# A change to a kernel

A Trainium2 kernel in raw Bass for eight cores. Each change is traced through the code before it is run; then its result is given, and at the end why.

## The inputs

From the reference program:

~~~python
D_MODEL = 1024
BATCH = 4
SEQ = 4096
DEPTH = 1
GRID_W = 64
NA_HEADS = 8
NA_HEAD_DIM = 64
NA_WIDTH = NA_HEADS * NA_HEAD_DIM
NA_WIN_ROWS = 8
NA_WIN_COLS = 16
F_GROUPS = 4
F_GROUP_DIM = 128
F_WIDTH = F_GROUPS * F_GROUP_DIM
MEM_TOKENS = 256
MEM_HEADS = 4
MEM_HEAD_DIM = 128
MEM_WIDTH = MEM_HEADS * MEM_HEAD_DIM
N_BRANCHES = 3
D_FF = 4 * D_MODEL
IN_WIDTH = 3 * NA_WIDTH + F_WIDTH + MEM_WIDTH + N_BRANCHES * D_MODEL
EPS = 1e-6
NEG_INF = -1e30
def setup_inputs(seed: int = 0) -> dict:
    key = jax.random.key(seed)
    ks = jax.random.split(key, 20)
    f32 = jnp.float32
    def w(k, shape, fan_in):
        return jax.random.normal(k, shape, f32) * (fan_in ** -0.5)
    def gain(k, n):
        return 1.0 + 0.02 * jax.random.normal(k, (n,), f32)
    return {
        "x": jax.random.normal(ks[0], (BATCH, SEQ, D_MODEL), f32),
        "mem": jax.random.normal(ks[1], (BATCH, MEM_TOKENS, D_MODEL), f32),
        "norm1_g": gain(ks[2], D_MODEL),
        "w_in": w(ks[3], (D_MODEL, IN_WIDTH), D_MODEL),
        "b_gate": 0.01 * jax.random.normal(ks[4], (N_BRANCHES * D_MODEL,), f32),
        "na_q_g": gain(ks[5], NA_HEAD_DIM),
        "na_k_g": gain(ks[6], NA_HEAD_DIM),
        "na_rpb": 0.1 * jax.random.normal(ks[7], (NA_HEADS, 2 * NA_WIN_ROWS - 1, 2 * NA_WIN_COLS - 1), f32),
        "w_na_o": w(ks[8], (NA_WIDTH, D_MODEL), NA_WIDTH),
        "w_f": w(ks[9], (F_WIDTH, D_MODEL), F_WIDTH),
        "mem_norm_g": gain(ks[10], D_MODEL),
        "w_mem_kv": w(ks[11], (D_MODEL, 2 * MEM_WIDTH), D_MODEL),
        "mem_q_g": gain(ks[12], MEM_HEAD_DIM),
        "mem_k_g": gain(ks[13], MEM_HEAD_DIM),
        "w_mem_o": w(ks[14], (MEM_WIDTH, D_MODEL), MEM_WIDTH),
        "w_out": w(ks[15], (D_MODEL, D_MODEL), D_MODEL),
        "norm2_g": gain(ks[16], D_MODEL),
        "w_ff1": w(ks[17], (D_MODEL, D_FF), D_MODEL),
        "w_ff2": w(ks[18], (D_FF, D_MODEL), D_FF),
    }
~~~

## The kernel

This version passes the check below. Parts that the changes do not touch are left out, as marked.

~~~python
from contextlib import ExitStack
import numpy as np
import ml_dtypes
import concourse.bass as bass
import concourse.mybir as mybir
from concourse.bass_utils import run_bass_kernel_spmd
F32 = mybir.dt.float32
BF16 = mybir.dt.bfloat16
AF = mybir.ActivationFunctionType
ALU = mybir.AluOpType
EPS = 1e-6
NEG = -1e30
D = 1024
# ... lines 14 to 21 left out
V_G1, V_G2, V_GM, V_BG, V_QG, V_KG, V_MQG, V_MKG = 0, 8, 16, 24, 48, 49, 50, 51
NVEC = 64
NBLK = 17
MEM_BLK = 5
def _mixed(*lists):
    return [it for its in zip(*lists) for it in its]
def _tb(kind, tb):
    return [(kind, tb, hp) for hp in range(4)]
def _vt(t0, n=4):
    return [("v", t, 0) for t in range(t0, t0 + n)]
ITEMS = (_vt(0) + _tb("k", 0) + _tb("q", 0) + _mixed(_vt(4), _tb("k", 1), _tb("q", 1))
# ... lines 33 to 35 left out
NORMED = [i for i, it in enumerate(ITEMS) if it[0] in ("k", "q", "mk")]
UNIT = {i: u for u, i in enumerate(NORMED)}
# ... lines 38 to 44 stand in the diff
def item_cols(it):
    return 256 if it[0] == "mk" or (it[0] == "k" and it[1] == 4) else 512
def blocks_needed(it):
    kind, a, b = it
    if kind in ("mk", "mv"):
        return MEM_BLK + 1
    last = a // 2 if kind == "v" else min(2 * a + 1, 8)
    return (last if last < MEM_BLK else last + 1) + 1
SB = [0]
for _n in range(64):
    SB.append(SB[-1] + (na_band(_n % 16)[1] + 1) // 2)
SCORE_BANKS, OUT_BANKS = (0, 1, 2, 7), (3, 4)
# ... lines 57 to 59 left out
KT_OFF, VA_OFF, QT_OFF = R1_OFF, R1_OFF + 9216, R1_OFF + 18576
KM_OFF, VM_OFF = R1_OFF + 26768, R1_OFF + 27792
W0 = R1_OFF + 28816
ARENA = W0 + 43008
def build():
    nc = bass.Bass("TRN2", target_bir_lowering=False)
    def dram(n, s, d, kind="ExternalInput"):
        return nc.dram_tensor(n, s, d, kind=kind).ap()
    xt_d = dram("xT", [16, 128, 2048], F32)
    memt_d = dram("memT", [128, 2048], F32)
    wqkv_d = dram("w_qkv", [3, 128, 8, 512], F32)
    wu_d = dram("w_u", [128, 8, 512], F32)
    wmq_d = dram("w_mq", [128, 8, 512], F32)
# ... lines 73 to 88 left out
    with st:
        def sb(n, s, d):
            return st.enter_context(nc.sbuf_tensor(n, s, d))
        def sem(n):
            return st.enter_context(nc.semaphore(n))
# ... lines 94 to 96 left out
        def regf(off, n):
            return ar[:, off:off + 2 * n].bitcast(F32)
        cst = sb("cst", [128, 4, 128], BF16)
        vec = sb("vec", [128, NVEC], F32)
# ... lines 101 to 103 left out
        ps = [st.enter_context(nc.psum_tensor("ps%d" % i, [128, 512], F32)) for i in range(8)]
        psb = [p[:].bitcast(BF16) for p in ps]
        ident, blk64, ones, row_dft = cst[:, 0, :], cst[:, 1, :], cst[:, 2, :], cst[:, 3, :]
        HT = reg(HT_OFF, 32768).rearrange("p (k t) -> p k t", k=8)
        KT = reg(KT_OFF, 9216).rearrange("p (h t) -> p h t", h=4)
        Va = reg(VA_OFF, NFR * 520).rearrange("p (f h e) -> p f h e", f=NFR, h=8)
        QT = reg(QT_OFF, 8192).rearrange("p (h t) -> p h t", h=4)
        kmT = reg(KM_OFF, 1024).rearrange("p (h t) -> p h t", h=4)
        vm = reg(VM_OFF, 1024).rearrange("p (c d) -> p c d", c=2)
# ... lines 113 to 119 left out
        wqkv = [reg(W0 + 30720 + 4096 * i, 4096).rearrange("p (k c) -> p k c", k=8) for i in range(3)]
# ... lines 121 to 127 left out
        nab = [reg(o, 3328).rearrange("p (c q) -> p c q", c=26) for o in (W0 + 26624, W0 + 15616)]
# ... lines 129 to 133 left out
        wmq = reg(QT_OFF, 4096).rearrange("p (k c) -> p k c", k=8)
        mtq = [regf(QT_OFF + 4096 + 1024 * i, 512) for i in range(3)]
        omT = reg(W0 + 8192, 8192).rearrange("p (k t) -> p k t", k=4)
        mqb = [reg(W0 + 24576 + 512 * i, 512) for i in range(2)]
        pt = [reg(W0 + 25600 + 512 * i, 512) for i in range(4)]
        msq = [reg(W0 + 27648 + 512 * i, 512) for i in range(2)]
        mtf = [regf(W0 + 28672 + 1024 * i, 512) for i in range(4)]
        Z = reg(W0 + 16384, 8192).rearrange("p (m t) -> p m t", m=4)
# ... lines 142 to 144 left out
        Wf2 = reg(R1_OFF + 8192, 4096).rearrange("p (m c) -> p m c", m=4)
        wf = reg(R1_OFF + 12288, 4096).rearrange("p (g c) -> p g c", g=4)
        cwf = reg(R1_OFF + 16384, 11 * 128).rearrange("p (n c) -> p n c", n=11)
        wout = reg(R1_OFF + 12288, 8192).rearrange("p (k c) -> p k c", k=8)
        tmpf = [regf(R1_OFF + 20480 + 1024 * i, 512) for i in range(6)]
        mT = upper
        x1 = [regf(W0 + 8192 * ((tb + 3) % 4), 4096).rearrange("p (k t) -> p k t", k=8) for tb in range(4)]
        nsq = [reg(R1_OFF + 8192 + 512 * i, 512) for i in range(4)]
        nrs = [regf(R1_OFF + 10240 + 1024 * i, 512) for i in range(2)]
        h2T = HT[:, :, 0:2048]
        ffw = [W0 + 32768, R1_OFF]
# ... lines 156 to 167 stand in the diff
        p_it, v_it = sem("p_it"), sem("v_it")
        f_sq, f_s, f_ln, f_ex = sem("f_sq"), sem("f_s"), sem("f_ln"), sem("f_ex")
        v_wu, g_qz, v_qz = sem("v_wu"), sem("g_qz"), sem("v_qz")
        d_nab, a_nab = [sem("d_nab%d" % i) for i in range(2)], sem("a_nab")
        p_s, a_e, v_pm, p_o = sem("p_s"), sem("a_e"), sem("v_pm"), sem("p_o")
        v_r, v_on, p_ot, a_ot = sem("v_r"), sem("v_on"), sem("p_ot"), sem("a_ot")
        p_u, v_u, p_x, a_x = sem("p_u"), sem("v_u"), sem("p_x"), sem("a_x")
        d_xo = [sem("d_xo%d" % i) for i in range(4)]
        d_xt, d_tab, p_z, az, vz = sem("d_xt"), sem("d_tab"), sem("p_z"), sem("a_z"), sem("v_z")
        d_wmq, p_mq, v_mq = sem("d_wmq"), sem("p_mq"), sem("v_mq")
# ... lines 178 to 184 stand in the diff
        p_x1, v_x1 = sem("p_x1"), sem("v_x1")
        n_sq, n_s, n_ln, n_rs, v_ht = sem("n_sq"), sem("n_s"), sem("n_ln"), sem("n_rs"), sem("v_ht")
        d_w1, d_w2 = [sem("d_w1_%d" % i) for i in range(2)], [sem("d_w2_%d" % i) for i in range(2)]
# ... lines 188 to 193 stand in the diff
                e.wait_ge(az, 2 * b + (1 if i == 0 else 2))
            else:
                e.wait_ge(vz, 3 * b + i)
        def sync_prog(e):
            e.dma_start(out=cst[:], in_=cst_d).then_inc(d_cst, 16)
# ... lines 199 to 211 stand in the diff
                e.wait_ge(a_x, i + 1)
                for c2 in range(2):
# ... lines 214 to 220 left out
            e.dma_start(out=cwf, in_=cwf_d).then_inc(d_cwf, 16)
# ... lines 222 to 229 left out
            for i in range(32):
                tb, d = i // 8, i % 8
                if d % 2 == 1 and i < 30:
                    e.wait_ge(v_f2, 7 * 32 + i + 1)
                    e.dma_start(out=y[tb, :, d - 1:d + 1, :], in_=x1[tb][:, d - 1:d + 1, :]).then_inc(d_y, 16)
                elif i >= 30:
                    e.wait_ge(v_f2, 7 * 32 + i + 1)
# ... lines 237 to 248 stand in the diff
            e.wait_ge(v_wu, 4)
            e.dma_start(out=wuf, in_=wu_d[:, 4:8, :]).then_inc(d_wu, 16)
            e.wait_ge(v_wu, 8)
            e.dma_start(out=nab[0], in_=nab_d[0]).then_inc(d_nab[0], 16)
# ... lines 253 to 256 left out
            for hp in range(1, 4):
                if hp == 1:
                    e.wait_ge(v_it, len(ITEMS))
                    e.wait_ge(v_h, 8 * NBLK)
# ... lines 261 to 269 stand in the diff
                e.dma_start(out=wg[dc], in_=wg_d[dc]).then_inc(d_wg[dc], 16)
            for i in range(16):
                e.wait_ge(m_cp, i + 1)
                if i >= 2:
                    e.wait_ge(m_s, i - 1)
                e.tensor_tensor(out=msq[i % 2], in0=mtq[i % 3], in1=mtq[i % 3], op=ALU.mult).then_inc(m_sq, 1)
# ... lines 276 to 278 left out
            e.wait_ge(p_wf, 8)
# ... lines 280 to 292 left out
        def wait_bank_read(e, g):
            grp, i = g // 48, g % 48
            if i < 16:
                e.wait_ge(a_rl, 16 * grp + i + 1)
# ... lines 297 to 303 stand in the diff
            def token_sums(n):
                out = ps[7][:, (n % 2) * 256:(n % 2) * 256 + 256]
# ... lines 306 to 311 left out
                for k in range(8):
                    if n == 0 and k == 4:
                        e.wait_ge(a_sq, 2)
                    ins = e.matmul(out, lhsT=ones, rhs=sq[n % 2][:, k * 256:(k + 1) * 256], start=(k == 0), stop=(k == 7))
                ins.then_inc(p_ss, 1)
            def head_sums(i):
                u, n = UNIT[i], item_cols(ITEMS[i])
                if u >= 2:
                    e.wait_ge(f_ln, u - 1)
                e.wait_ge(f_sq, u + 1)
                mat = ones if ITEMS[i][0] == "mk" else blk64
# ... lines 323 to 330 stand in the diff
                    e.wait_ge(v_h, 8 * blocks_needed(it))
# ... lines 332 to 341 stand in the diff
                        ins = e.matmul(out, lhsT=wkv[:, k, b * 128:(b + 1) * 128], rhs=hm[:, k, :], start=(k == 0), stop=(k == 7))
                    elif kind == "mv":
# ... lines 344 to 350 stand in the diff
            for i in range(len(ITEMS)):
                project(i)
                if i - 1 in UNIT:
                    head_sums(i - 1)
                if i in SUMS_AFTER:
                    token_sums(SUMS_AFTER[i])
            head_sums(len(ITEMS) - 1)
            def fourier_in(i, half):
                if half == 0 and i >= 2:
                    e.wait_ge(a_x, i - 1)
                for k in range(4 * half, 4 * half + 4):
                    ins = e.matmul(ps[5 + i % 2][:], lhsT=HT[:, k, i:4096:32], rhs=wu[:, k, :], start=(k == 0), stop=(k == 7))
# ... lines 363 to 367 left out
            def scores(n):
                hp, tl = n // 16, n % 16
# ... lines 370 to 372 left out
                for j in range(nb):
# ... lines 374 to 377 left out
                    ins = e.matmul(ps[SCORE_BANKS[use % 4]][:, (j % 2) * 256:(j % 2) * 256 + 256], lhsT=KT[:, hp, f * 128:(f + 1) * 128],
# ... lines 379 to 381 left out
            def outputs(n):
                hp, tl, par = n // 16, n % 16, n % 2
# ... lines 384 to 387 left out
                for hh in range(2):
                    for j in range(nb):
                        ins = e.matmul(ps[OUT_BANKS[par]][:, hh * 65:(hh + 1) * 65], lhsT=PTm[n % 3][:, j * 256 + hh * 128:j * 256 + (hh + 1) * 128],
                                       rhs=Va[:, b0 + j, 2 * hp + hh, :], start=(j == 0), stop=(j == nb - 1))
                ins.then_inc(p_o, 1)
            def turn_outputs(n):
                par = n % 2
                e.wait_ge(v_on, n + 1)
# ... lines 396 to 409 stand in the diff
            fourier_in(0, 0)
            fourier_in(0, 1)
            e.wait_ge(v_it, len(ITEMS))
            e.wait_ge(a_ln, NBLK)
            for s in range(68):
                if s < 64:
                    scores(s)
                if 2 <= s < 66:
# ... lines 418 to 441 stand in the diff
                        e.wait_ge(m_ln, u - 1)
                    e.wait_ge(m_sq, u + 1)
                    e.matmul(ps[(2, 7)[u % 2]][:], lhsT=ones, rhs=msq[u % 2], start=True, stop=True).then_inc(m_s, 1)
                if i >= 2:
                    if m >= 1:
                        e.wait_ge(v_mo, m)
# ... lines 448 to 504 stand in the diff
                            else:
                                att = oT if br == 0 else omT
                                ins = e.matmul(py[:], lhsT=wos[s][:, br // 2, k, :], rhs=att[:, k, tsl], start=(k == 0), stop=(k == 3))
                        ins.then_inc(p_y, 1)
            def norm_sums(w):
                tb, d = w // 8, w % 8
                if d == 0 and tb >= 2:
                    e.wait_ge(n_ln, tb - 1)
                elif w == 0:
                    e.wait_ge(a_g, 96)
# ... lines 515 to 521 stand in the diff
                if d == 0:
                    e.wait_ge(v_m, 5 * (29 + tb))
                if w >= 6:
                    e.wait_ge(v_x1, w - 5)
                elif w % 2 == 0:
                    e.wait_ge(a_g, 93 + w // 2)
# ... lines 528 to 534 stand in the diff
            for grp in range(8):
                s = grp % 2
                e.wait_ge(d_w1[s], 16 * (grp // 2 + 1))
                for i in range(16):
# ... lines 539 to 550 left out
                    for k in range(8):
                        ins = e.matmul(ff_bank(g)[:], lhsT=w1s[s][:, k, fc * 128:(fc + 1) * 128], rhs=h2T[:, k, tb * 512:(tb + 1) * 512], start=(k == 0), stop=(k == 7))
# ... lines 553 to 565 left out
        def scalar_prog(e):
            def token_squares(n):
                if n == 0:
                    e.wait_ge(d_xa, 16)
                    e.activation(out=sq[0][:, 0:1024], in_=xb[0][:, 0:1024], func=AF.Square).then_inc(a_sq, 1)
                    e.wait_ge(d_x[0], 16)
                    e.activation(out=sq[0][:, 1024:2048], in_=xb[0][:, 1024:2048], func=AF.Square).then_inc(a_sq, 1)
                    return
                e.wait_ge(d_x[n % 3], 16 * (n // 3 + 1))
                if n >= 2:
                    e.wait_ge(p_ss, n - 1)
                e.activation(out=sq[n % 2], in_=xb[n % 3], func=AF.Square).then_inc(a_sq, 1)
            def token_rstd(n):
                e.wait_ge(p_ss, n + 1)
                if n >= 2:
                    e.wait_ge(v_h, 8 * (n - 1))
                r = rs[n % 2]
                e.activation(out=r, in_=ps[7][:, (n % 2) * 256:(n % 2) * 256 + 256], func=AF.Ln, scale=1.0 / D, bias=EPS).then_inc(a_ln, 1)
                e.wait_ge(a_ln, n + 1)
                e.activation(out=r, in_=r, func=AF.Exp, scale=-0.5).then_inc(a_rs, 1)
            def head_squares(i):
# ... lines 587 to 590 left out
                e.activation(out=hsq[u % 2][:, :n], in_=ps[i % 5][:, :n], func=AF.Square).then_inc(f_sq, 1)
            def head_rstd(i):
                u, n = UNIT[i], item_cols(ITEMS[i])
# ... lines 594 to 596 left out
                if u >= 2:
                    e.wait_ge(v_it, NORMED[u - 2] + 1)
# ... lines 599 to 606 stand in the diff
                    head_squares(i)
# ... lines 608 to 622 stand in the diff
                    hp, tl, par = n // 16, n % 16, n % 2
                    e.wait_ge(p_ot, n + 1)
                    e.activation(out=oT[:, hp, tl * 128:(tl + 1) * 128], in_=psb[OUT_BANKS[par]][:, 512:640], func=AF.Copy).then_inc(a_ot, 1)
                if s < 64:
# ... lines 627 to 630 left out
                    for bi in range((nb + 1) // 2):
                        use = SB[n] + bi
                        ncol = min(512, (nb - 2 * bi) * 256)
                        e.wait_ge(p_s, use + 1)
                        e.activation(out=PTr[par][:, bi * 512:bi * 512 + ncol], in_=ps[SCORE_BANKS[use % 4]][:, 0:ncol], func=AF.Exp).then_inc(a_e, 1)
                if s % 2 == 1 and s // 2 < 32:
                    i = s // 2
                    e.wait_ge(p_x, i + 1)
# ... lines 639 to 646 stand in the diff
                    if m >= 2:
# ... lines 648 to 654 stand in the diff
                        e.wait_ge(v_mq, u - 1)
                    e.wait_ge(m_s, u + 1)
                    e.activation(out=t1, in_=ps[(2, 7)[u % 2]][:], func=AF.Ln, scale=1.0 / 128, bias=EPS).then_inc(m_ln, 1)
                    e.wait_ge(m_ln, u + 1)
                    e.activation(out=t1, in_=t1, func=AF.Exp, scale=-0.5).then_inc(m_ex, 1)
                if i >= 2:
                    t = mtf[2 + m % 2]
# ... lines 662 to 695 stand in the diff
                tb, d = w // 8, w % 8
                e.wait_ge(v_x1, w + 1)
                if w >= 4:
                    e.wait_ge(n_s, w - 3)
                e.activation(out=nsq[w % 4], in_=x1[tb][:, d, :], func=AF.Square).then_inc(n_sq, 1)
# ... lines 701 to 717 left out
        def column_copies(op, b, m, bank, np_, kw):
            pr = slice(0, np_ if np_ else 128)
            src = bank[pr, :].rearrange("p (w j) -> p w j", j=16)
            dst = Z[pr, m, :].rearrange("p (w c) -> p w c", c=64)
            if b:
                up = 57 - 8 * b
                for lo in (0, 8):
                    d0 = 8 * b if lo == 0 else up
                    yield op(out=dst[:, :, d0:d0 + 8], in_=src[:, :, lo:lo + 8], **kw)
                return
            yield op(out=dst[:, :, 0:8], in_=src[:, :, 0:8], **kw)
            yield op(out=dst[:, :, 57:64], in_=src[:, :, 8:15], **kw)
            yield op(out=dst[:, :, 32:33], in_=src[:, :, 15:16], **kw)
        def vector_prog(e):
            def token_scale(n):
# ... lines 733 to 735 left out
                for k in range(8):
                    dst = hm[:, k, :] if n == MEM_BLK else HT[:, k, 256 * b:256 * b + 256]
                    e.scalar_tensor_tensor(out=dst, in0=xb[n % 3][:, k * 256:(k + 1) * 256], scalar=vec[:, gcol + k:gcol + k + 1],
                                           in1=rs[n % 2], op0=ALU.mult, op1=ALU.mult).then_inc(v_h, 1)
            def take(i):
                kind, a, b = it = ITEMS[i]
# ... lines 742 to 747 left out
                if kind == "mv":
                    e.wait_ge(p_it, i + 1)
                    e.tensor_copy(out=vm[:, a, :], in_=src).then_inc(v_it, 1)
# ... lines 751 to 753 left out
                if kind == "mk":
                    dst, gain = kmT[:, b, :], vec[:, V_MKG:V_MKG + 1]
                elif kind == "k":
# ... lines 757 to 762 stand in the diff
            e.tensor_scalar(out=vec2[:, 0:1], in0=vec[:, V_QG:V_QG + 1], scalar1=0.125, scalar2=None, op0=ALU.mult).then_inc(v_vec2, 1)
            e.tensor_scalar(out=vec2[:, 1:2], in0=vec[:, V_MQG:V_MQG + 1], scalar1=float(128 ** -0.5), scalar2=None, op0=ALU.mult).then_inc(v_vec2, 1)
            e.wait_ge(v_vec2, 2)
            e.wait_ge(v_one, 1)
            def fold_wu(half):
                e.wait_ge(d_wu, 16 * (half + 1))
                w = wu[:, 4 * half:4 * half + 4, :]
                A, B = wuf[:, :, 0:256], wuf[:, :, 256:512]
                A4, B4 = A.rearrange("p k (g i) -> p k g i", g=4), B.rearrange("p k (g i) -> p k g i", g=4)
                e.tensor_tensor(out=w[:, :, 0:256], in0=A, in1=B, op=ALU.add).then_inc(v_wu, 1)
                e.tensor_tensor(out=w[:, :, 260:512].rearrange("p k (g i) -> p k g i", g=4), in0=A4[:, :, :, 1:64], in1=B4[:, :, :, 1:64], op=ALU.subtract).then_inc(v_wu, 1)
                e.wait_ge(v_wu, 4 * half + 1)
                e.tensor_copy(out=w[:, :, 0:256:64], in_=A[:, :, 0:256:64]).then_inc(v_wu, 1)
                e.tensor_copy(out=w[:, :, 256:260], in_=B[:, :, 0:256:64]).then_inc(v_wu, 1)
# ... lines 777 to 782 stand in the diff
                    take(i - 1)
                if i not in UNIT:
# ... lines 785 to 790 stand in the diff
                    e.wait_ge(g_qz, 1)
# ... lines 792 to 794 left out
            for s in range(67):
# ... lines 796 to 801 left out
                if s >= 3:
                    n = s - 3
                    par = n % 2
                    pov = ps[OUT_BANKS[par]][:, 0:130].rearrange("p (h e) -> p h e", h=2)
# ... lines 806 to 810 left out
                    e.tensor_tensor(out=onb[par][:].rearrange("p (h d) -> p h d", h=2), in0=pov[:, :, 0:64],
                                    in1=rc[:, 2 * par:2 * par + 2].unsqueeze(2).to_broadcast([128, 2, 64]), op=ALU.mult).then_inc(v_on, 1)
                if s < 64:
# ... lines 814 to 820 stand in the diff
                    e.tensor_tensor(out=PTm[n % 3][:, 0:nb * 256], in0=PTr[par][:, 0:nb * 256],
                                    in1=nab[hp % 2][:, 2 * voff:2 * (voff + nb), :].rearrange("p c q -> p (c q)"), op=ALU.mult).then_inc(v_pm, 1)
                    if tl == 4 and hp < 3:
                        if hp == 0:
                            e.wait_ge(g_qz, 2)
# ... lines 826 to 844 stand in the diff
                    if u >= 2:
# ... lines 846 to 873 stand in the diff
                e.wait_ge(n_rs, tb + 1)
                e.scalar_tensor_tensor(out=h2T[:, d, tb * 512:(tb + 1) * 512], in0=x1[tb][:, d, :], scalar=vec[:, V_G2 + d:V_G2 + d + 1],
                                       in1=nrs[tb % 2], op0=ALU.mult, op1=ALU.mult).then_inc(v_ht, 1)
            for w in range(32):
                tb, d = w // 8, w % 8
# ... lines 879 to 885 stand in the diff
            for d in range(8):
                normed(3, d)
            for grp in range(8):
                for i in range(32):
# ... lines 890 to 894 left out
                    e.tensor_tensor(out=x1[tb][:, d, :], in0=ff_bank(g)[:], in1=x1[tb][:, d, :], op=ALU.add).then_inc(v_f2, 1)
# ... lines 896 to 1001 left out
    cols = np.concatenate([g * 128 + i for g in range(4)] + [g * 128 + np.where(i == 0, 64, 128 - i) for g in range(4)])
    w_gate = np.zeros((8, 128, 4096), np.float32)
    na_o, mem_o = _chunks(f(w_na_o)), _chunks(f(w_mem_o))
    for dc in range(8):
# ... lines 1006 to 1042 left out
~~~

## The check

Each version is built for the chip and then run in the instruction-level simulator with its race detector on. The run must end, and the outputs must be finite and agree with the reference within bounds. A version can fail by a data race, a semaphore race, a deadlock, NaN or inf, wrong values, a read of memory that it has not written, or a refusal by the build. The simulator fills memory that was never written with NaN and refuses most reads of bytes that still belong to an earlier tile.

## Change 1, to the kernel above

~~~diff
--- before.py
+++ after.py
@@ -38,7 +38,9 @@
 NU1 = len(NORMED)
 LAST_MEM = ITEMS.index(("mk", 0, 3))
 LAST_Q = ITEMS.index(("q", 3, 3))
-SUMS_AFTER = {1: 1, 5: 2, 9: 3, 15: 4, 17: 5, 21: 6, 24: 7, 27: 8, 30: 9, 33: 10, 36: 11, 39: 12, 42: 13, 45: 14, 48: 15, 51: 16}
+SUMS_AFTER = {1: 1, 7: 2, 10: 3, 15: 4, 17: 5, 21: 6, 24: 7, 27: 8, 30: 9, 33: 10, 36: 11, 39: 12, 42: 13, 45: 14, 48: 15, 51: 16}
+SQ_AFTER = {5: 2, 8: 3, 10: 4, **{i: n + 1 for i, n in SUMS_AFTER.items() if 4 <= n < NBLK - 1}}
+CAST_AFTER = {1: 1, 7: 2}
 WU_AFTER, QZ_AFTER = (36, 43), 56
 def h_block(n):
     return n if n < MEM_BLK else n - 1
@@ -156,12 +158,15 @@
         w1s = [reg(o, 4096).rearrange("p (k c) -> p k c", k=8) for o in ffw]
         w2s = [reg(o + 4096, 4096).rearrange("p (k c) -> p k c", k=4) for o in ffw]
         aTs = [upper[:, 4 * i:4 * i + 4, :] for i in range(2)]
+        WORDER = ((2, 0), (1, 1), (0, 0))
+        wst = [regf(o, 4096).rearrange("p (k c) -> p k c", k=8) for o in (W0 + 22528, QT_OFF)]
         def h_rows(k, r0, n):
             return HT[:, k, r0 * 64:(r0 + n) * 64]
         d_cst = sem("d_cst")
         d_x = [sem("d_x%d" % i) for i in range(3)]
         d_xa = sem("d_xa")
-        d_wqkv = [sem("d_wqkv%d" % i) for i in range(3)]
+        d_wa, d_wb = [sem("d_wa%d" % i) for i in range(3)], [sem("d_wb%d" % i) for i in range(3)]
+        v_cw, a_cw = sem("v_cw"), sem("a_cw")
         d_wkv, d_wu = sem("d_wkv"), sem("d_wu")
         v_vec2, v_one = sem("v_vec2"), sem("v_one")
         a_sq, p_ss, a_ln, a_rs, v_h = sem("a_sq"), sem("p_ss"), sem("a_ln"), sem("a_rs"), sem("v_h")
@@ -178,7 +183,7 @@
         m_cp, m_sq, m_s, m_ln, m_ex = sem("m_cp"), sem("m_sq"), sem("m_s"), sem("m_ln"), sem("m_ex")
         p_ms, a_me, p_mo, p_md = sem("p_ms"), sem("a_me"), sem("p_mo"), sem("p_md")
         a_ml, a_mx, v_mo = sem("a_ml"), sem("a_mx"), sem("v_mo")
-        d_wf, d_cwf, p_wf, a_wf = sem("d_wf"), sem("d_cwf"), sem("p_wf"), sem("a_wf")
+        d_wf, d_cwf, p_wf, v_wf = sem("d_wf"), sem("d_cwf"), sem("p_wf"), sem("v_wf")
         d_wg, d_wout = [sem("d_wg%d" % i) for i in range(2)], sem("d_wout")
         p_g, p_y, a_g, v_m = sem("p_g"), sem("p_y"), sem("a_g"), sem("v_m")
         d_xr = [sem("d_xr%d" % i) for i in range(4)]
@@ -188,6 +193,11 @@
         p_f1, a_rl, a_at, p_f2, v_f2, d_y = sem("p_f1"), sem("a_rl"), sem("a_at"), sem("p_f2"), sem("v_f2"), sem("d_y")
         FOLD = {0: [(0, 0), (1, 1)], 1: [(2, 2), (3, 3)], 2: [(0, 4), (1, 5), (2, 6), (3, 7)], 3: [(1, 8), (2, 9), (3, 10)]}
         ZUSE = [(0, 0, "a"), (1, 0, "v"), (2, 64, "v"), (2, 0, "v"), (3, 64, "a")]
+        def z_bank(q):
+            return ps[(q + 5) % 8]
+        BR = (0, 2, 1)
+        def gate_banks(idx):
+            return ps[(2 * idx + 1) % 8], ps[(2 * idx + 2) % 8]
         def z_taken(e, q):
             b, i = q // 5, q % 5
             if ZUSE[i][2] == "a":
@@ -199,13 +209,22 @@
             e.dma_start(out=vec[:], in_=vecs_d).then_inc(d_cst, 16)
             e.dma_start(out=xb[0][:, 0:1024], in_=xt_d[0][:, 0:1024]).then_inc(d_xa, 16)
             e.dma_start(out=xb[0][:, 1024:2048], in_=xt_d[0][:, 1024:2048]).then_inc(d_x[0], 16)
+            def load_w(n):
+                wi, stage = WORDER[n]
+                e.dma_start(out=wst[stage][:, 0:4, :], in_=wqkv_d[wi][:, 0:4, :]).then_inc(d_wa[wi], 16)
+                e.dma_start(out=wst[stage][:, 4:8, :], in_=wqkv_d[wi][:, 4:8, :]).then_inc(d_wb[wi], 16)
+            load_w(0)
             for n in range(1, NBLK):
-                if n == 2:
-                    e.wait_ge(d_wqkv[2], 16)
                 if n >= 3:
                     e.wait_ge(v_h, 8 * (n - 2))
                 src = memt_d if n == MEM_BLK else xt_d[h_block(n)]
                 e.dma_start(out=xb[n % 3], in_=src).then_inc(d_x[n % 3], 16)
+                if n == 1:
+                    load_w(1)
+                elif n == 2:
+                    e.wait_ge(v_cw, 1)
+                    e.wait_ge(a_cw, 1)
+                    load_w(2)
             e.wait_ge(p_it, len(ITEMS))
             e.dma_start(out=ftab, in_=tab_d).then_inc(d_tab, 16)
             for i in range(32):
@@ -237,12 +256,8 @@
                     e.dma_start(out=y[tb, :, d, :], in_=x1[tb][:, d, :]).then_inc(d_y, 16)
             e.wait_ge(d_y, 17 * 16)
         def gpsimd_prog(e):
-            e.dma_start(out=wqkv[2], in_=wqkv_d[2]).then_inc(d_wqkv[2], 16)
-            e.wait_ge(d_x[1], 16)
-            e.dma_start(out=wqkv[1], in_=wqkv_d[1]).then_inc(d_wqkv[1], 16)
-            e.wait_ge(d_x[2], 16)
-            e.dma_start(out=wqkv[0], in_=wqkv_d[0]).then_inc(d_wqkv[0], 16)
-            e.wait_ge(d_wqkv[0], 16)
+            e.wait_ge(v_cw, 3)
+            e.wait_ge(a_cw, 3)
             e.dma_start(out=wkv, in_=wview(w_mem_kv)).then_inc(d_wkv, 16)
             e.wait_ge(p_it, LAST_MEM + 1)
             e.dma_start(out=wuf, in_=wu_d[:, 0:4, :]).then_inc(d_wu, 16)
@@ -261,9 +276,8 @@
                 else:
                     e.wait_ge(v_pm, 16 * (hp - 1))
                 e.dma_start(out=nab[hp % 2], in_=nab_d[hp]).then_inc(d_nab[hp % 2], 16)
-                if hp == 2:
-                    e.wait_ge(v_qz, 8)
-                    e.dma_start(out=wmq, in_=wmq_d).then_inc(d_wmq, 16)
+            e.wait_ge(v_qz, 8)
+            e.dma_start(out=wmq, in_=wmq_d).then_inc(d_wmq, 16)
             e.wait_ge(p_o, 64)
             e.dma_start(out=wf, in_=w_f.rearrange("(g p) c -> p g c", p=128)).then_inc(d_wf, 16)
             for dc in range(2):
@@ -297,7 +311,11 @@
             else:
                 e.wait_ge(v_f2, 32 * grp + i - 16 + 1)
         def ff_bank(g):
-            return ps[(g + 2) % 8]
+            return ps[(g + 3) % 8]
+        def out_bank(w):
+            return ps[1 + w % 6]
+        def sums_bank(tb):
+            return ps[(7, 0)[tb % 2]]
         def merged_mul(idx):
             return (idx // 3) * 5 + (1, 2, 4)[idx % 3]
         def tensor_prog(e):
@@ -323,8 +341,8 @@
                 e.matmul(ps[5 + u % 2][:, :n], lhsT=mat, rhs=hsq[u % 2][:, :n], start=True, stop=True).then_inc(f_s, 1)
             def project(i):
                 kind, a, b = it = ITEMS[i]
-                n = item_cols(it)
-                out = ps[i % 5][:, :n]
+                cols = item_cols(it)
+                out = ps[i % 5][:, :cols]
                 if i >= 5:
                     e.wait_ge(v_it, i - 4)
                 if i > 0:
@@ -332,10 +350,15 @@
                 if kind in ("mk", "mv"):
                     e.wait_ge(d_wkv, 16)
                 else:
-                    e.wait_ge(d_wqkv["qkv".index(kind)], 16)
+                    n = "vkq".index(kind) + 1
+                    e.wait_ge(v_cw, n)
+                    if i > 0:
+                        e.wait_ge(a_cw, n)
                 for k in range(8):
                     if i == 0:
                         e.wait_ge(v_h, k + 1)
+                        if k == 4:
+                            e.wait_ge(a_cw, 1)
                     if kind == "v":
                         ins = e.matmul(out, lhsT=h_rows(k, 2 * a, 2), rhs=wqkv[2][:, k, :], start=(k == 0), stop=(k == 7))
                     elif kind == "mk":
@@ -344,7 +367,7 @@
                         ins = e.matmul(out, lhsT=hm[:, k, a * 128:(a + 1) * 128], rhs=wkv[:, k, 512:1024], start=(k == 0), stop=(k == 7))
                     else:
                         w = wqkv["qkv".index(kind)][:, k, b * 128:(b + 1) * 128]
-                        ins = e.matmul(out, lhsT=w, rhs=h_rows(k, 8 * a, n // 64), start=(k == 0), stop=(k == 7))
+                        ins = e.matmul(out, lhsT=w, rhs=h_rows(k, 8 * a, cols // 64), start=(k == 0), stop=(k == 7))
                 ins.then_inc(p_it, 1)
             e.wait_ge(d_cst, 32)
             token_sums(0)
@@ -396,14 +419,26 @@
                 e.transpose(out=psb[OUT_BANKS[par]][:, 512:640], in_=onb[par][:], identity=ident).then_inc(p_ot, 1)
             def query_projection(i):
                 h, tb = i // 4, i % 4
-                if i == 0:
-                    e.wait_ge(a_e, SB[64])
+                if i < 2:
+                    e.wait_ge(a_x, 31 + i)
                     e.wait_ge(d_wmq, 16)
-                if i >= 2:
+                else:
                     e.wait_ge(m_cp, i - 1)
                 for k in range(8):
-                    ins = e.matmul(ps[i % 2][:], lhsT=wmq[:, k, h * 128:(h + 1) * 128], rhs=h_rows(k, 8 * tb, 8), start=(k == 0), stop=(k == 7))
+                    ins = e.matmul(ps[5 + i % 2][:], lhsT=wmq[:, k, h * 128:(h + 1) * 128], rhs=h_rows(k, 8 * tb, 8), start=(k == 0), stop=(k == 7))
                 ins.then_inc(p_mq, 1)
+            def fold_wf(q):
+                m, half = q // 2, q % 2
+                if q == 0:
+                    e.wait_ge(d_wf, 16)
+                    e.wait_ge(d_cwf, 16)
+                if q < 2:
+                    e.wait_ge(m_cp, 15 + q)
+                else:
+                    e.wait_ge(v_wf, q - 1)
+                for n, (g, i) in enumerate(FOLD[m]):
+                    ins = e.matmul(ps[5 + q % 2][:], lhsT=cwf[:, i, :], rhs=wf[:, g, half * 512:(half + 1) * 512], start=(n == 0), stop=(n == len(FOLD[m]) - 1))
+                ins.then_inc(p_wf, 1)
             e.wait_ge(f_ln, NU1)
             e.wait_ge(v_h, 8 * NBLK)
             e.wait_ge(v_wu, 8)
@@ -418,24 +453,28 @@
                     outputs(s - 2)
                 if s < 62:
                     fourier_in((s + 2) // 2, s % 2)
-                if s in (64, 65):
-                    query_projection(s - 64)
+                if s in (62, 64):
+                    query_projection((s - 62) // 2)
                 if 3 <= s < 67:
                     turn_outputs(s - 3)
                 if s % 2 == 0 and s // 2 < 32:
                     row_transform(s // 2)
+            e.wait_ge(a_e, SB[64])
             e.wait_ge(a_ot, 64)
             e.wait_ge(a_x, 32)
             for i in range(18):
-                if 2 <= i < 16:
-                    query_projection(i)
                 m, h = i - 2, (i - 2) // 4
                 if i >= 2:
                     e.wait_ge(v_mq, m + 1)
                     if m >= 1:
                         e.wait_ge(a_me, 2 * m)
                     for c in range(2):
-                        e.matmul(ps[3 + c][:], lhsT=kmT[:, h, c * 128:(c + 1) * 128], rhs=mqb[m % 2], start=True, stop=True).then_inc(p_ms, 1)
+                        e.matmul(ps[c][:], lhsT=kmT[:, h, c * 128:(c + 1) * 128], rhs=mqb[m % 2], start=True, stop=True).then_inc(p_ms, 1)
+                if 2 <= i < 16:
+                    query_projection(i)
+                if i >= 16:
+                    for q in (4 * (i - 16), 4 * (i - 16) + 1):
+                        fold_wf(q)
                 if 1 <= i < 17:
                     u = i - 1
                     if u >= 2:
@@ -448,57 +487,58 @@
                         e.wait_ge(a_ml, m)
                     for c in range(2):
                         e.wait_ge(a_me, 2 * m + c + 1)
-                        ins = e.matmul(ps[5][:], lhsT=vm[:, c, h * 128:(h + 1) * 128], rhs=pt[(2 * m + c) % 4], start=(c == 0), stop=(c == 1))
+                        ins = e.matmul(ps[3][:], lhsT=vm[:, c, h * 128:(h + 1) * 128], rhs=pt[(2 * m + c) % 4], start=(c == 0), stop=(c == 1))
                     ins.then_inc(p_mo, 1)
                     for c in range(2):
-                        ins = e.matmul(ps[6][:], lhsT=ones, rhs=pt[(2 * m + c) % 4], start=(c == 0), stop=(c == 1))
+                        ins = e.matmul(ps[4][:], lhsT=ones, rhs=pt[(2 * m + c) % 4], start=(c == 0), stop=(c == 1))
                     ins.then_inc(p_md, 1)
+                if i >= 16:
+                    for q in (4 * (i - 16) + 2, 4 * (i - 16) + 3):
+                        fold_wf(q)
             e.wait_ge(d_tab, 16)
             e.wait_ge(d_xt, 32)
             for q in range(20):
                 b, (m, c0, _) = q // 5, ZUSE[q % 5]
                 if q == 0:
-                    e.wait_ge(m_cp, 16)
+                    e.wait_ge(v_wf, 8)
+                elif q == 2:
                     e.wait_ge(m_ln, 16)
                 elif q == 3:
                     e.wait_ge(a_me, 32)
-                elif q == 5:
+                elif q == 6:
                     e.wait_ge(v_mo, 16)
-                elif q == 6:
+                elif q == 7:
                     e.wait_ge(a_ml, 16)
                 if q >= 8:
                     z_taken(e, q - 8)
-                pos = ps[q % 8][:].rearrange("p (w j) -> p w j", j=16)
+                pos = z_bank(q)[:].rearrange("p (w j) -> p w j", j=16)
                 for jj in range(8):
                     out = pos[:, :, jj:16 - jj:15 - 2 * jj].rearrange("p w h -> p h w")
                     ins = e.matmul(out, lhsT=XT[:, 2 * b + jj // 4, jj % 4, m * 128:(m + 1) * 128],
                                    rhs=ftab[:, 8 * b + jj, c0:c0 + 64].rearrange("p (h w) -> p h w", h=2), start=True, stop=True)
                 ins.then_inc(p_z, 1)
-            e.wait_ge(d_wf, 16)
-            e.wait_ge(d_cwf, 16)
-            for q in range(8):
-                m, half = q // 2, q % 2
-                z_taken(e, 12 + q)
-                for n, (g, i) in enumerate(FOLD[m]):
-                    ins = e.matmul(ps[(12 + q) % 8][:], lhsT=cwf[:, i, :], rhs=wf[:, g, half * 512:(half + 1) * 512], start=(n == 0), stop=(n == len(FOLD[m]) - 1))
-                ins.then_inc(p_wf, 1)
             for dc in range(8):
                 s = dc % 2
                 e.wait_ge(d_wg[s], 16 * (dc // 2 + 1))
                 for tb in range(4):
                     tsl = slice(tb * 512, (tb + 1) * 512)
-                    for br in range(3):
-                        idx = (dc * 4 + tb) * 3 + br
-                        pg, py = ps[2 * idx % 8], ps[(2 * idx + 1) % 8]
+                    for pos, br in enumerate(BR):
+                        idx = (dc * 4 + tb) * 3 + pos
+                        pg, py = gate_banks(idx)
                         if idx >= 4:
                             e.wait_ge(a_g, idx - 3)
                         else:
-                            e.wait_ge(a_wf, 8)
+                            z_taken(e, 12 + 2 * idx)
                         for k in range(8):
                             ins = e.matmul(pg[:], lhsT=gws[s][:, br, k, :], rhs=h_rows(k, 8 * tb, 8), start=(k == 0), stop=(k == 7))
                         ins.then_inc(p_g, 1)
                         if idx >= 4:
                             e.wait_ge(v_m, merged_mul(idx - 4))
+                        else:
+                            z_taken(e, 13 + 2 * idx)
+                        if idx == 2:
+                            z_taken(e, 18)
+                            z_taken(e, 19)
                         for k in range(4):
                             if br == 1:
                                 ins = e.matmul(py[:], lhsT=Wf2[:, k, dc * 128:(dc + 1) * 128], rhs=Z[:, k, tsl], start=(k == 0), stop=(k == 3))
@@ -515,7 +555,7 @@
                 elif w == 8:
                     e.wait_ge(v_m, 160)
                 e.wait_ge(n_sq, w + 1)
-                e.matmul(ps[6 + tb % 2][:], lhsT=ones, rhs=nsq[w % 4], start=(d == 0), stop=(d == 7)).then_inc(n_s, 1)
+                e.matmul(sums_bank(tb)[:], lhsT=ones, rhs=nsq[w % 4], start=(d == 0), stop=(d == 7)).then_inc(n_s, 1)
             e.wait_ge(d_wout, 16)
             for w in range(32):
                 tb, d = w // 8, w % 8
@@ -528,7 +568,7 @@
                 else:
                     e.wait_ge(v_m, merged_mul(92 + w // 2))
                 for k in range(8):
-                    ins = e.matmul(ps[w % 6][:], lhsT=wout[:, k, d * 128:(d + 1) * 128], rhs=mT[:, k, tb * 512:(tb + 1) * 512], start=(k == 0), stop=(k == 7))
+                    ins = e.matmul(out_bank(w)[:], lhsT=wout[:, k, d * 128:(d + 1) * 128], rhs=mT[:, k, tb * 512:(tb + 1) * 512], start=(k == 0), stop=(k == 7))
                 ins.then_inc(p_x1, 1)
                 if w >= 2:
                     norm_sums(w - 2)
@@ -599,8 +639,13 @@
                 e.activation(out=t, in_=ps[5 + u % 2][:, :n], func=AF.Ln, scale=inv, bias=EPS).then_inc(f_ln, 1)
                 e.wait_ge(f_ln, u + 1)
                 e.activation(out=t, in_=t, func=AF.Exp, scale=-0.5).then_inc(f_ex, 1)
+            def cast_w(n):
+                wi, stage = WORDER[n]
+                e.wait_ge(d_wb[wi], 16)
+                e.activation(out=wqkv[wi][:, 4:8, :], in_=wst[stage][:, 4:8, :], func=AF.Copy).then_inc(a_cw, 1)
             token_squares(0)
             token_rstd(0)
+            cast_w(0)
             token_squares(1)
             for i in range(len(ITEMS)):
                 if i in UNIT:
@@ -608,15 +653,19 @@
                 if i - 1 in UNIT:
                     head_rstd(i - 1)
                 if i in SUMS_AFTER:
-                    n = SUMS_AFTER[i]
-                    token_rstd(n)
-                    if n + 1 < NBLK:
-                        token_squares(n + 1)
+                    token_rstd(SUMS_AFTER[i])
+                if i in CAST_AFTER:
+                    cast_w(CAST_AFTER[i])
+                if i in SQ_AFTER:
+                    token_squares(SQ_AFTER[i])
             head_rstd(len(ITEMS) - 1)
-            def bias_exp(hp):
-                e.wait_ge(d_nab[hp % 2], 16 * (hp // 2 + 1))
-                e.activation(out=nab[hp % 2], in_=nab[hp % 2], func=AF.Exp).then_inc(a_nab, 1)
-            bias_exp(0)
+            def bias_exp(hp, piece):
+                if piece == 0:
+                    e.wait_ge(d_nab[hp % 2], 16 * (hp // 2 + 1))
+                c = slice(*((0, 7), (7, 14), (14, 20), (20, 26))[piece])
+                e.activation(out=nab[hp % 2][:, c, :], in_=nab[hp % 2][:, c, :], func=AF.Exp).then_inc(a_nab, 1)
+            for piece in range(4):
+                bias_exp(0, piece)
             for s in range(68):
                 if s >= 4:
                     n = s - 4
@@ -639,8 +688,8 @@
                     if i >= 4:
                         e.wait_ge(d_xo[i % 4], 32 * (i // 4))
                     e.activation(out=Xr[i % 4], in_=ps[5 + i % 2][:], func=AF.Copy).then_inc(a_x, 1)
-                if s in (8, 28, 44):
-                    bias_exp({8: 1, 28: 2, 44: 3}[s])
+                if s // 16 < 3 and s % 16 >= 12:
+                    bias_exp(s // 16 + 1, s % 16 - 12)
             for i in range(1, 18):
                 m, u = i - 2, i - 1
                 if i >= 2:
@@ -648,7 +697,7 @@
                         e.wait_ge(p_md, m - 1)
                     for c in range(2):
                         e.wait_ge(p_ms, 2 * m + c + 1)
-                        e.activation(out=pt[(2 * m + c) % 4], in_=ps[3 + c][:], func=AF.Exp).then_inc(a_me, 1)
+                        e.activation(out=pt[(2 * m + c) % 4], in_=ps[c][:], func=AF.Exp).then_inc(a_me, 1)
                 if i < 17:
                     t1 = mtf[u % 2]
                     if u >= 2:
@@ -662,34 +711,30 @@
                     if m >= 2:
                         e.wait_ge(v_mo, m - 1)
                     e.wait_ge(p_md, m + 1)
-                    e.activation(out=t, in_=ps[6][:], func=AF.Ln).then_inc(a_ml, 1)
+                    e.activation(out=t, in_=ps[4][:], func=AF.Ln).then_inc(a_ml, 1)
                     e.wait_ge(a_ml, m + 1)
                     e.activation(out=t, in_=t, func=AF.Exp, scale=-1.0).then_inc(a_mx, 1)
             for b in range(4):
                 for i, m in ((0, 0), (4, 3)):
                     q = 5 * b + i
                     e.wait_ge(p_z, q + 1)
-                    for ins in column_copies(e.activation, b, m, ps[q % 8], 0, dict(func=AF.Copy)):
+                    for ins in column_copies(e.activation, b, m, z_bank(q), 0, dict(func=AF.Copy)):
                         pass
                     ins.then_inc(az, 1)
-            for q in range(8):
-                m, half = q // 2, q % 2
-                e.wait_ge(p_wf, q + 1)
-                e.activation(out=Wf2[:, m, half * 512:(half + 1) * 512], in_=ps[(12 + q) % 8][:], func=AF.Copy).then_inc(a_wf, 1)
             for idx in range(96):
-                setn, br = idx // 3, idx % 3
+                setn, pos = idx // 3, idx % 3
                 dc = setn // 4
-                bcol = V_BG + br * 8 + dc
+                bcol = V_BG + BR[pos] * 8 + dc
                 if setn >= 2:
                     e.wait_ge(v_m, 5 * (setn - 1))
                 e.wait_ge(p_g, idx + 1)
-                e.activation(out=tmpf[3 * (setn % 2) + br], in_=ps[2 * idx % 8][:], func=AF.Sigmoid, bias=vec[:, bcol:bcol + 1]).then_inc(a_g, 1)
+                e.activation(out=tmpf[3 * (setn % 2) + pos], in_=gate_banks(idx)[0][:], func=AF.Sigmoid, bias=vec[:, bcol:bcol + 1]).then_inc(a_g, 1)
             def norm_rstd(tb):
                 r = nrs[tb % 2]
                 if tb >= 2:
                     e.wait_ge(v_ht, 8 * (tb - 1))
                 e.wait_ge(n_s, 8 * tb + 8)
-                e.activation(out=r, in_=ps[6 + tb % 2][:], func=AF.Ln, scale=1.0 / D, bias=EPS).then_inc(n_ln, 1)
+                e.activation(out=r, in_=sums_bank(tb)[:], func=AF.Ln, scale=1.0 / D, bias=EPS).then_inc(n_ln, 1)
                 e.wait_ge(n_ln, tb + 1)
                 e.activation(out=r, in_=r, func=AF.Exp, scale=-0.5).then_inc(n_rs, 1)
             for w in range(32):
@@ -757,6 +802,9 @@
                     dst, gain = KT[:, b, a * 512:a * 512 + n], vec[:, V_KG:V_KG + 1]
                 else:
                     dst, gain = QT[:, b, a * 512:a * 512 + n], vec2[:, 0:1]
+                if it == ("q", 0, 0):
+                    e.wait_ge(v_cw, 2)
+                    e.wait_ge(a_cw, 2)
                 e.scalar_tensor_tensor(out=dst, in0=src, scalar=gain, in1=tf[u % 2][:, :n], op0=ALU.mult, op1=ALU.mult).then_inc(v_it, 1)
             e.memset(Va[:, :, :, 64:65], 1.0).then_inc(v_one, 1)
             e.wait_ge(d_cst, 32)
@@ -777,6 +825,11 @@
             def copy_queries(hp):
                 for hh, pr in enumerate((H0, H1)):
                     e.tensor_copy(out=qzz[hp % 2][pr, :, hh, :], in_=QT[pr, hp, :].rearrange("p (t q) -> p t q", t=16)).then_inc(v_qz, 1)
+            def cast_w(n):
+                wi, stage = WORDER[n]
+                e.wait_ge(d_wa[wi], 16)
+                e.tensor_copy(out=wqkv[wi][:, 0:4, :], in_=wst[stage][:, 0:4, :]).then_inc(v_cw, 1)
+            cast_w(0)
             token_scale(0)
             for i in range(len(ITEMS)):
                 if i - 1 in UNIT:
@@ -785,6 +838,8 @@
                     take(i)
                 if i in SUMS_AFTER:
                     token_scale(SUMS_AFTER[i])
+                if i in CAST_AFTER:
+                    cast_w(CAST_AFTER[i])
                 if i in WU_AFTER:
                     fold_wu(WU_AFTER.index(i))
                 if i == QZ_AFTER:
@@ -814,7 +869,7 @@
                     n, hp, tl, par = s, s // 16, s % 16, s % 2
                     b0, nb, voff = na_band(tl)
                     if tl == 0:
-                        e.wait_ge(a_nab, hp + 1)
+                        e.wait_ge(a_nab, 4 * hp + 4)
                     e.wait_ge(a_e, SB[n + 1])
                     if n >= 3:
                         e.wait_ge(p_o, n - 2)
@@ -826,19 +881,26 @@
                         else:
                             e.wait_ge(p_s, SB[16 * hp])
                         copy_queries(hp + 1)
+            def store_wf(q):
+                m, half = q // 2, q % 2
+                e.wait_ge(p_wf, q + 1)
+                e.tensor_copy(out=Wf2[:, m, half * 512:(half + 1) * 512], in_=ps[5 + q % 2][:]).then_inc(v_wf, 1)
             for i in range(19):
+                if i >= 3:
+                    m = i - 3
+                    h, tb = m // 4, m % 4
+                    e.wait_ge(p_mo, m + 1)
+                    e.wait_ge(a_mx, m + 1)
+                    e.tensor_tensor(out=omT[:, h, tb * 512:(tb + 1) * 512], in0=ps[3][:], in1=mtf[2 + m % 2], op=ALU.mult).then_inc(v_mo, 1)
                 if i < 16:
                     e.wait_ge(p_mq, i + 1)
                     if i >= 3:
                         e.wait_ge(m_sq, i - 2)
                         e.wait_ge(v_mq, i - 2)
-                    e.tensor_copy(out=mtq[i % 3], in_=ps[i % 2][:]).then_inc(m_cp, 1)
-                if i >= 3:
-                    m = i - 3
-                    h, tb = m // 4, m % 4
-                    e.wait_ge(p_mo, m + 1)
-                    e.wait_ge(a_mx, m + 1)
-                    e.tensor_tensor(out=omT[:, h, tb * 512:(tb + 1) * 512], in0=ps[5][:], in1=mtf[2 + m % 2], op=ALU.mult).then_inc(v_mo, 1)
+                    e.tensor_copy(out=mtq[i % 3], in_=ps[5 + i % 2][:]).then_inc(m_cp, 1)
+                if i >= 16:
+                    for q in {16: (0, 1), 17: (4, 5), 18: (6, 7)}[i]:
+                        store_wf(q)
                 if 1 <= i < 17:
                     u = i - 1
                     e.wait_ge(m_ex, u + 1)
@@ -846,28 +908,31 @@
                         e.wait_ge(p_ms, 2 * (u - 1))
                     e.wait_ge(m_cp, u + 1)
                     e.scalar_tensor_tensor(out=mqb[u % 2], in0=mtq[u % 3], scalar=vec2[:, 1:2], in1=mtf[u % 2], op0=ALU.mult, op1=ALU.mult).then_inc(v_mq, 1)
+                if i == 16:
+                    store_wf(2)
+                    store_wf(3)
             for b in range(4):
                 for i, m, np_ in ((1, 1, 0), (2, 2, 0), (3, 2, 4)):
                     q = 5 * b + i
                     e.wait_ge(p_z, q + 1)
                     if i == 3:
                         e.wait_ge(vz, 3 * b + 2)
-                    for ins in column_copies(e.tensor_copy, b, m, ps[q % 8], np_, {}):
+                    for ins in column_copies(e.tensor_copy, b, m, z_bank(q), np_, {}):
                         pass
                     ins.then_inc(vz, 1)
             done = 0
             for idx in range(96):
-                setn, br = idx // 3, idx % 3
+                setn, pos = idx // 3, idx % 3
                 dc, tb = setn // 4, setn % 4
-                acc, sg = tmpf[3 * (setn % 2)], tmpf[3 * (setn % 2) + br]
+                acc, sg = tmpf[3 * (setn % 2)], tmpf[3 * (setn % 2) + pos]
                 e.wait_ge(a_g, idx + 1)
                 e.wait_ge(p_y, idx + 1)
-                e.tensor_tensor(out=sg, in0=sg, in1=ps[(2 * idx + 1) % 8][:], op=ALU.mult).then_inc(v_m, 1)
+                e.tensor_tensor(out=sg, in0=sg, in1=gate_banks(idx)[1][:], op=ALU.mult).then_inc(v_m, 1)
                 done += 1
-                if br == 0:
+                if pos == 0:
                     continue
                 e.wait_ge(v_m, done)
-                dst = acc if br == 1 else mT[:, dc, tb * 512:(tb + 1) * 512]
+                dst = acc if pos == 1 else mT[:, dc, tb * 512:(tb + 1) * 512]
                 e.tensor_tensor(out=dst, in0=acc, in1=sg, op=ALU.add).then_inc(v_m, 1)
                 done += 1
             def normed(tb, d):
@@ -879,7 +944,7 @@
                 if d == 0:
                     e.wait_ge(d_xr[tb], 32)
                 e.wait_ge(p_x1, w + 1)
-                e.tensor_tensor(out=x1[tb][:, d, :], in0=ps[w % 6][:], in1=x1[tb][:, d, :], op=ALU.add).then_inc(v_x1, 1)
+                e.tensor_tensor(out=x1[tb][:, d, :], in0=out_bank(w)[:], in1=x1[tb][:, d, :], op=ALU.add).then_inc(v_x1, 1)
                 if tb >= 1 and d >= 4:
                     normed(tb - 1, 2 * d - 8)
                     normed(tb - 1, 2 * d - 7)
~~~

### Trace

1. The hunks, in order.
 - Tables: SUMS_AFTER moves blocks 2 and 3 to items 7 and 10; SQ_AFTER and CAST_AFTER are new.
 - Buffers: `wst` is two fp32 stages at W0+22528 and QT_OFF. Semaphores d_wa, d_wb, v_cw, a_cw replace d_wqkv; v_wf replaces a_wf.
 - Banks: z_bank, gate_banks, out_bank, sums_bank, ff_bank(g+3).
 - Sync loads the weights fp32; gpsimd loses its three casting loads and moves wmq after the hp loop.
 - Tensor: project waits, query_projection on banks 5/6, fold_wf moved into the memory loop, memory scores on 0/1, outputs on 3/4.
 - Scalar: cast_w, split bias_exp, BR order. Vector: cast_w, store_wf, reordered memory loop.

2. Staging space. regf(off, 4096) covers 8192 bf16 units. Stage 0 is W0+22528..30720, ending exactly where wqkv[0] (W0+30720) begins; wqkv[2] ends at W0+43008 = ARENA. Stage 1 is QT_OFF..+8192, exactly QT. Does QT get written before stage 1 is read? WORDER[1] = (1,1) is k. take of ("q",0,0) waits v_cw>=2 and a_cw>=2, both stage-1 casts. Later q takes follow on the same queue. Closed by those waits.

3. Stage 0 reuse. load_w(2) writes stage 0 after v_cw>=1 and a_cw>=1, which are the two halves of cast 0. What else lives at W0+22528..30720 during phase 1? xb, sq, hsq, tf and wkv are in omitted lines; wuf, nab[0] (W0+26624) and similar come later. gpsimd's wkv load now waits v_cw>=3 and a_cw>=3, consistent with wkv sharing stage 0; the layout itself is unseen. wuf waits p_it LAST_MEM+1, later still.

4. Counters. v_cw is incremented only by vector's cast_w and a_cw only by scalar's, each in order n=0,1,2, so value n+1 means casts 0..n. project: "vkq".index(kind)+1 gives v 1, k 2, q 3, matching WORDER (2,1,0). Item 0 waits a_cw>=1 only at k==4, the first chunk that scalar casts. Item 1 waits a_cw>=1 itself. d_wa and d_wb are separate per weight, one 16 each.

5. Order of early items: _vt(0) is items 0–3 v; _tb("k",0) 4–7; _tb("q",0) 8–11; mixed 12–23: v4,k1,q1,v5,k1,q1 and so on. Cast 1 (k) follows item 1 on vector and scalar; item 4 needs it. Cast 2 (q) follows item 7; item 8 needs it. On vector at i=7, UNIT contains 4..7, so take(6) runs, then token_scale(2), then cast_w(2). Does load_w(2) arrive? Sync at n=2 issues xb[2] without a wait, then waits v_cw>=1 and a_cw>=1, then issues. No cycle: casts 0 come early.

6. Sync at n=3 waits v_h>=8, at n=4 v_h>=16, at n=5 v_h>=24. Scalar cast 2 comes after token_rstd(2) at i=7, which needs p_ss 3. Tensor emits token_sums(2) at i=7 after head_sums(6); it needs a_sq for n=2. Scalar's squares: SQ_AFTER[5]=2 comes at item 5, before item 7. SQ 3 follows item 8: sq[1] needs p_ss>=2 (item 1), and d_x[0] second load needs v_h>=8. SQ 4 after item 10, following token_rstd(3) at 10. token_sums(4) at 15; SUMS 15:4 gives SQ 5 at item 15. The comprehension covers n=4..15: block 5..16. All blocks 0..16 are squared once, in order. a_sq counts: block 0 gives two, then one each, unchanged.

7. Block needs. v item t needs block t//2; items 2 and 3 need block 1, scaled after item 1. Item 4 is k tb0: min(1,8)=1, so 2 blocks. Item 8 likewise. Item 12 is v4: block 2, 3 blocks, scaled at 7. Item 13 is k1: last 3, so 4 blocks, scaled at 10. v5 at 15: block 2. v6 at 18: block 3. Fine. Could vector's token_scale(2) at i=7 wait on something needing a later item? It needs a_rs 3, from scalar at item 7 after head_squares(7) and head_rstd(6). head_squares(7) needs p_it 8; project(7) needs v_it>=3: taken. Tensor token_sums(2) at 7 follows head_sums(6). No cycle. SUMS 10 likewise: token_sums(3) needs a_sq for block 3, squared after item 8; that waits x block 3, needing v_h>=8. Fine.

8. Vector cast_w(0) precedes token_scale(0); the Trainium skill gives ACT and DVE strict FIFO queues. Vector's wait for d_wa[2] holds only a load that sync issues unconditionally after x block 0. Operands: fp32 SBUF to bf16 SBUF, legal for both; the plain fp32 DMA is on an HWDGE queue without cast, as the skill's DMA page permits. wqkv_d is F32 and `[wi][:, 0:4, :]` matches wst [128,4,512].

9. Is stage 1's QT region also used elsewhere in phase 1? wmq and mtq share QT later, after v_qz>=8. wmq's load now comes after hp=3's wait, v_pm>=32, and the nab load; v_qz>=8 is the last copy_queries at tl==4, hp==2 (s=36). It is met. query_projection(0) at s=62 waits d_wmq. mtq writes after m_cp; QT is dead after v_qz 8, and wmq already orders that.

10. query_projection banks 5/6. Bank 5 at i=0: fourier_in(30) used ps[5], read by a_x 31; wait a_x>=31. Bank 6: fourier_in(31), a_x>=32 at s=64. Is a_x 31 issued before tensor needs it? Scalar issues i=30 at s=61 after p_x 31. Tensor at s=62 needs fourier_in 30 finished, issued at s=59 at the latest: (59+2)//2=30, half 1. Row_transform(30) and (31) run at s=60 and 62, using what the omitted lines show; row_transform may write bank 5 or 6: a_x reads `ps[5 + i % 2]` after p_x, so row_transform(i) writes ps[5+i%2] again. Row_transform(30) at tensor s=60, then a_x 31 read at scalar s=61. Row_transform(31) at s=62, after query_projection(0) on bank 5; it writes bank 6; a_x 32 at s=63. Query_projection(1) at s=64 waits 32. Clear. Vector m_cp 1 waits p_mq in its later loop.

11. Deadlock possibility: tensor at s=62 waits a_x>=31 at scalar s=61, which includes exp for n=61 (p_s, issued) and oT n=57 (p_ot). Fine. HT read by query projection remains intact.

12. Memory loop. Banks 0,1 for scores: nothing pending after a_e SB[64], waited before. Banks 3/4: a_ot 64. Squares sums use (2,7): score banks, a_e covers them. At i: ps scores m wait a_me>=2m. Order now: scores before query_projection(i), which waits m_cp>=i-1. Scores m=i-2 wait v_mq>=i-1. Vector at trip i: omT(i-3), m_cp(i), then v_mq(i-1). For tensor i=2: v_mq>=1 from vector trip 1, requiring m_cp 2 (p_mq 2 done) and m_ex 1 (m_s 1 at tensor i=1). Then query_projection(2): m_cp>=1. Vector trip 2: p_mq 3. Trip 3: omT(0) needs p_mo 1 and a_mx 1, emitted at tensor i=2 after sums u=1. p_mo then needs a_me 1,2 from scalar i=2. Good: tensor i=2 m_s u=1 needs m_sq 2, gpsimd after m_cp 2. Tensor i=3: v_mq>=2 from vector trip 2, needing m_ex 2 from scalar i=2: after a_me 1,2. No cycle. p_mo at m≥1 waits v_mo>=m: m=1 at tensor i=3 needs v_mo 1, vector trip 3 start. Good.

13. fold_wf at tensor i=16: q=0 waits m_cp 15, q=1 m_cp 16, before sums u=15 needing m_sq 16. gpsimd msq needs no fold. Wf then q=2,3 wait v_wf 1,2: vector i=16 stores 0,1, then v_mq(15) needs m_ex 16 (sums u=15, issued at tensor i=16 before q=2). Then stores 2,3. Tensor q=2,3 sit after p_mo m=14, which waits v_mo>=14: omT m=13 at vector i=16 start. a_me 30 from scalar. Good. Tensor i=17: v_mq>=16 met; scores 15; q=4,5 wait v_wf 3,4: vector i=16 end. p_mo m=15 waits v_mo 15 at vector i=17 start (m=14). q=6,7 wait v_wf 5,6, from vector 17 stores. Vector 18: omT 15, stores 6,7. Fits.

14. Wf2 destination R1_OFF+8192..12288: KT (R1..9216) and Va (9216..18576). Dead after attention; wf and cwf are at R1+12288 and 16384 within Va; d_wf waits p_o 64, d_cwf earlier wait unseen, fold waits both. Store_wf follows PE work after p_o 64 through p_wf. tmpf at R1+20480 lies in QT (18576..26768): first used in the gate stage. wg buffers load after p_wf>=8 and possibly a count that formerly used a_wf; printed lines keep `e.wait_ge(p_wf, 8)`; no a_wf is printed left. KT's scores are done. qzz placement is unseen but precedes.

15. z banks: q -> (q+5)%8: q0 5, q1 6, q2 7, q3 0, q4 1, q5 2, q6 3, q7 4. v_wf 8 covers 5,6; m_ln 16 covers 7 and 2; a_me 32 covers 0,1; v_mo 16 bank 3; a_ml 16 bank 4. Exact. Z (W0+16384..24576) against mqb (W0+24576) is disjoint.

16. Gates: banks 2idx+1, 2idx+2. idx0: 1,2; z q=12 bank 1, 13 bank 2. idx1: 3,4 = q 14,15. idx2: 5,6 = q 16,17. idx3: 7,0 = q 18,19. Z data use is now pos 2 (br=1), idx 2: waits z_taken 18,19 plus 16,17; az needs max 8: q=19 is i=4, az 8; q=18 is i=3, vz 12. All Z copies complete. Wf2 readiness: tensor waited v_wf 8 at q=0. z_taken ties tmpf? tmpf write by scalar overlaps mtq (QT+4096=R1+22672) read earlier, before m_cp/v_mq chains reaching a_g via PE. gpsimd reads of mtq: m_sq 16 precedes m_s 16.

17. Out banks: final gates idx 92..95: 2idx+1 mod 8: 1,3,5,7 with y 2,4,6,0. out_bank(w)=1..6: w even bank 1,3,5 waits a_g 93+w/2 (idx 92..94); odd 2,4,6 waits merged_mul(92+w//2). sums 7 waits a_g 96; bank 0 waits v_m 160. ff_bank starts (g+3)%8: bank 3 onwards; before it was 2 with out w%6. Old: w=26..31 banks 2,3,4,5,0,1, sums 6,7; new shifts by one: 3..6,1,2, sums 7,0. ff old 2,3,4,5,6,7,0,1; new 3,4,5,6,7,0,1,2. A consistent shift, so omitted guards carry over. sums old tb2 →6, tb3→7; new 7, 0. Consistent.

18. bias_exp split: nab[1] pieces at s=12..15; vector needs 4hp+4 at s=16. Load of hp=1 waits unseen lines plus v_it and v_h; a_nab increments four per hp. hp=2 writes nab[0] after v_pm 16, met at vector s=15, loaded by s=28. hp=3: v_pm 32, s=44. No other printed reader of a_nab. Scalar in s=12 waits d_nab[1]: gpsimd unconditional.

19. Forecast: nothing found open. The riskiest access is the fp32 stage overlaying QT, closed by the `("q", 0, 0)` waits, with stage 0's neighbours partly unseen. A pass is expected.

Verdict before the run: it passes the check (chance of passing: 77 in 100).

### Result

The version passed the check. It also gave the right result on a Trainium2 chip.

## Why change 1 passed

A near version deadlocked:

~~~text
DeadlockException: Deadlock detected!
simulate(): machine quiescent with 5 timeline(s) still parked — deadlock:
  Core 0: ACT waits for PE, PE waits for DVE, DVE waits for ACT.
  Core 0: ACT is stuck at I-8917 (EventSemaphore, just before kernel.py:703): m_s (Sem160) is 15 and must be >= 16. PE I-3157 (Matmult, kernel.py:483) would add 1, but comes 8 instructions after I-3149, where PE is stuck.
  Core 0: PE is stuck at I-3149 (EventSemaphore, just before kernel.py:440): v_wf (Sem173) is 0 and must be >= 1. DVE I-11076 (TensorCopy, kernel.py:905) would add 1, but comes 5 instructions after I-11071, where DVE is stuck; 7 more instructions would add to it.
[cut]
~~~

From that version to this one:

~~~diff
--- before.py
+++ after.py
@@ -474,5 +474,5 @@
                     query_projection(i)
                 if i >= 16:
-                    for q in range(4 * (i - 16), 4 * (i - 16) + 4):
+                    for q in (4 * (i - 16), 4 * (i - 16) + 1):
                         fold_wf(q)
                 if 1 <= i < 17:
@@ -493,4 +493,7 @@
                         ins = e.matmul(ps[4][:], lhsT=ones, rhs=pt[(2 * m + c) % 4], start=(c == 0), stop=(c == 1))
                     ins.then_inc(p_md, 1)
+                if i >= 16:
+                    for q in (4 * (i - 16) + 2, 4 * (i - 16) + 3):
+                        fold_wf(q)
             e.wait_ge(d_tab, 16)
             e.wait_ge(d_xt, 32)
@@ -879,4 +882,8 @@
                             e.wait_ge(p_s, SB[16 * hp])
                         copy_queries(hp + 1)
+            def store_wf(q):
+                m, half = q // 2, q % 2
+                e.wait_ge(p_wf, q + 1)
+                e.tensor_copy(out=Wf2[:, m, half * 512:(half + 1) * 512], in_=ps[5 + q % 2][:]).then_inc(v_wf, 1)
             for i in range(19):
                 if i >= 3:
@@ -892,4 +899,7 @@
                         e.wait_ge(v_mq, i - 2)
                     e.tensor_copy(out=mtq[i % 3], in_=ps[5 + i % 2][:]).then_inc(m_cp, 1)
+                if i >= 16:
+                    for q in {16: (0, 1), 17: (4, 5), 18: (6, 7)}[i]:
+                        store_wf(q)
                 if 1 <= i < 17:
                     u = i - 1
@@ -899,9 +909,7 @@
                     e.wait_ge(m_cp, u + 1)
                     e.scalar_tensor_tensor(out=mqb[u % 2], in0=mtq[u % 3], scalar=vec2[:, 1:2], in1=mtf[u % 2], op0=ALU.mult, op1=ALU.mult).then_inc(v_mq, 1)
-                if 16 <= i < 18:
-                    for q in range(4 * (i - 16), 4 * (i - 16) + 4):
-                        m, half = q // 2, q % 2
-                        e.wait_ge(p_wf, q + 1)
-                        e.tensor_copy(out=Wf2[:, m, half * 512:(half + 1) * 512], in_=ps[5 + q % 2][:]).then_inc(v_wf, 1)
+                if i == 16:
+                    store_wf(2)
+                    store_wf(3)
             for b in range(4):
                 for i, m, np_ in ((1, 1, 0), (2, 2, 0), (3, 2, 4)):
~~~

The near version broke at trip 16 of the memory loop, where PE, DVE and ACT wait on one another while `fold_wf` alternates banks 5 and 6.

The near version placed q=0 to 3 ahead of the last sums matmul in PE's order. `fold_wf(2)` runs `e.wait_ge(v_wf, q - 1)`, so v_wf >= 1: the wait at I-3149, eight instructions ahead of the matmul I-3157 that would make m_s 16. DVE stored q=0 only after the `mqb` product, whose `e.wait_ge(m_ex, u + 1)` needs 16; the copy I-11076 lies five instructions after DVE's stop, which matches that wait. ACT makes m_ex 16 only after m_s 16. The message prints PE's and ACT's waits; DVE's is derived.

Here PE issues only q=0 and 1, which wait on m_cp 15 and 16, then the sums, and `fold_wf(2)` and `fold_wf(3)` after `p_md`. DVE also runs `store_wf(0)` and `store_wf(1)` before the `m_ex` wait. By the code either move breaks the cycle; each alone is not run. `store_wf(2)` and `store_wf(3)` stay last in the trip, behind p_wf 3 and 4.

The rule comes from the code and the message: on in-order queues, a wait must not precede the instruction that its own release depends on.

The trace in hindsight. The forecast was right. Step 13 decided it: the sums u=15 are "issued at tensor i=16 before q=2", and stores 0 and 1 precede the `m_ex` wait. Step 19 ranked the QT overlay above this; the near run failed here instead.

Step 18, "gpsimd unconditional", is false: for hp=1 the load stands behind `e.wait_ge(v_it, len(ITEMS))` and `e.wait_ge(v_h, 8 * NBLK)`, and step 18 itself names both. Step 14's "wg buffers load after p_wf>=8" is false for the first two: `e.dma_start(out=wg[dc], in_=wg_d[dc])` for dc 0 and 1 follows `e.wait_ge(p_o, 64)` and stands ahead of `e.wait_ge(p_wf, 8)`; the loads behind that wait are left out. Step 9's "mtq writes after m_cp" is inexact: the copies into `mtq` are what raise m_cp, and they wait on p_mq, which lies behind d_wmq and so behind v_qz 8. Neither slip changes the forecast.

Steps 3, 10, 14, 17 and 18 rested partly on left-out lines: stage 0's neighbours, `row_transform`, any remaining a_wf, the feed-forward guards, the head of the nab loads. The pass settles these for the simulator; the right result on the chip shows no harm in that run.

To carry over. When PSUM-folding matmuls and their evacuation are moved into a pipelined loop, list each engine's order within the last trips and check that no wait stands ahead of the instruction that its release depends on.
